# A change to a kernel

A Trainium2 kernel in raw Bass. Each change is traced through the code before it is run; then its result is given, and at the end why.

## The inputs

From the reference program:

~~~python
D_MODEL = 1024
BATCH = 1
SEQ = 128
DEPTH = 1
DEC_BATCH = 1
DEC_SEQ = 256
PAST_LEN = 128
GRID_W = 64
D_MIX = D_MODEL
D_RNN = D_MIX // 2
D_FOURIER = D_MIX - D_RNN
RNN_HEADS = 8
RNN_HEAD_DIM = D_RNN // RNN_HEADS
CONV_W = 4
CONV_LEFT = 2
RG_C = 8.0
FOURIER_GROUPS = 4
FOURIER_GROUP_DIM = D_FOURIER // FOURIER_GROUPS
D_IN = 2 * D_RNN + D_FOURIER
N_GROUPS = 4
EXPERTS_PER_GROUP = 4
N_EXPERTS = N_GROUPS * EXPERTS_PER_GROUP
TOP_K = 2
D_EXPERT = D_MODEL // 2
ALPHA = (2.0 * DEPTH) ** 0.25
BETA = (8.0 * DEPTH) ** -0.25
LN_EPS = 1e-5
N_MOD = 6
kernel_name = "hybrid_rglru_fnet_hmoe_flow_step"
~~~

The reference program's inputs, by name, type and shape:

~~~text
x_prompt: float32 [1, 128, 1024]
x_sample: float32 [1, 256, 1024]
state_rglru: float32 [1, 1, 2, 512]
c: float32 [1, 1024]
c_ctx: float32 [1024]
ln_in_g: float32 [1024]
ln_in_b: float32 [1024]
w_ada: float32 [1, 1024, 6144]
b_ada: float32 [1, 6144]
w_in: float32 [1, 1024, 1536]
conv_w: float32 [1, 4, 512]
conv_b: float32 [1, 512]
rg_wa: float32 [1, 2, 8, 64, 64]
rg_ba: float32 [1, 2, 512]
rg_wi: float32 [1, 2, 8, 64, 64]
rg_bi: float32 [1, 2, 512]
rg_lam: float32 [1, 2, 512]
fn_w: float32 [1, 4, 128, 128]
fn_b: float32 [1, 512]
w_out: float32 [1, 1024, 1024]
ln1_g: float32 [1, 1024]
ln1_b: float32 [1, 1024]
router_g_w: float32 [1, 1024, 4]
router_g_b: float32 [1, 4]
router_e_w: float32 [1, 1024, 16]
router_e_b: float32 [1, 16]
ex_w_gate: float32 [1, 16, 1024, 512]
ex_w_up: float32 [1, 16, 1024, 512]
ex_w_down: float32 [1, 16, 512, 1024]
ln2_g: float32 [1, 1024]
ln2_b: float32 [1, 1024]
~~~

## The kernel

This version passes the check below. Parts that the changes do not touch are left out, as marked.

~~~python
from contextlib import ExitStack
import numpy as np
import concourse.bass as bass
from concourse import mybir
F32 = mybir.dt.float32
F32R = mybir.dt.float32r
BF16 = mybir.dt.bfloat16
FP16 = mybir.dt.float16
I32 = mybir.dt.int32
ALU = mybir.AluOpType
ACT = mybir.ActivationFunctionType
AX = mybir.AxisListType
P = 128
D = 1024
KD = D // P
SEQ = 128
LAT = 256
TOK = SEQ + LAT
NT = TOK // P
# ... lines 20 to 22 left out
NE = 16
# ... lines 24 to 43 left out
PASSES = 1 + -(-(TOK - CAP) // P)
NSLOT = 2 * TOK
ST = NSLOT // P
# ... lines 47 to 51 left out
C_ID = 0
# ... lines 53 to 57 left out
C_TOK = C_SEG + 3 * NE
C_IOTA = C_TOK + NT
NCONST = C_IOTA + NSLOT
# ... lines 61 to 66 left out
def constants():
# ... lines 68 to 92 left out
    f[:, F_LAT:F_LAT + 2 * LAT] = np.concatenate([co[:P], np.concatenate([co[P:P + 1], -si[1:P]])], axis=1)
    q = D // 4
# ... lines 95 to 97 left out
    pos = np.concatenate([np.sin(r), np.cos(r), np.sin(k), np.cos(k)], axis=-1).astype(np.float32)
    return c, f, pos
def build(nc, t):
    ctx = ExitStack()
    with ctx:
        def sem(name):
            return ctx.enter_context(nc.semaphore(name))
        def at(name, off, shape, dt=F32):
            return nc.alloc_sbuf_tensor_at(name, shape, dt, offset=off)
# ... lines 107 to 110 left out
        xn = at("xn", o, [P, NT, D])
        o += NT * D * 4
# ... lines 113 to 118 left out
        cst = keep("cst", [P, NCONST])
# ... lines 120 to 122 left out
        tok16 = keep("tok16", [P, NT], BF16)
# ... lines 124 to 130 left out
        selR = at("selR", mrow0, [P, 2, TOK], F32R)
        assert mrow0 + 2 * TOK * 4 <= place[0]
# ... lines 133 to 138 left out
        pw = keep("pw", [P, 2, NT])
# ... lines 140 to 145 left out
        cnt = keep("cnt", [P, 1 + NE + PASSES * NE + ST], I32)
        slot_tok = cnt[:, 1 + NE + PASSES * NE:]
# ... lines 148 to 152 left out
        rs = keep("rs", [P, 12, NT])
        seltmp = at("seltmp", router0, [P, TOK])
        A0 = place[0]
# ... lines 156 to 174 stand in the diff
        hTs = at("hTs", A0 + 38912, [P, KF, P])
        selT = [at("selT0", A0 + 40960, [P, TOK], F32R), at("selT1", A0 + 70016, [P, TOK], F32R)]
        y12 = at("y12", A0 + 43008, [P, NT, D])
        yh = at("yh", A0, [P, D], F32R)
        yl = at("yl", A0 + 4096, [P, D], F32R)
        yh2 = at("yh2", A0 + 30720, [P, D], F32R)
        yl2 = at("yl2", A0 + 34816, [P, D], F32R)
        gsum = at("gsum", A0 + 26624, [P, D])
        ztmp = at("ztmp", base + (3 * LAST - 1) % SLOTS * RB, [P, NT, D])
        ring.append(at("ring6", rows0 + 4 * D * 4, [P, UNIT]))
        g2r = at("g2r", rows0 + 4 * D * 4, [P, 2, D])
        ln2 = at("ln2", rows0 + 6 * D * 4, [P, 2, D])
        hT = at("hT", B0, [P, KD, W])
        mixT = at("mixT", B0 + 6272, [P, CR, TOK])
        rtmp = at("rtmp", B0 + KD * W * 4, [P, 2, W])
        assert KD * W * 4 + 2 * W * 4 <= RB and 6272 + CR * TOK * 4 <= KD * W * 4
        assert B0 + KD * W * 4 + 2 * W * 4 <= rows0
        o = rows0
        gr = at("gr", o, [P, CR, W]); o += CR * W * 4
        xf = at("xf", o, [P, FG, W]); o += FG * W * 4
        Z = at("Z", o, [P, 2, TOK]); o += 2 * TOK * 4
# ... lines 196 to 201 left out
        rows = at("rows", rows0, [P, 8, D])
        o = A0
        gtmp = at("gtmp", o, [P, 3, 4, W])
        pos = at("pos", o, [P, 2, D])
        o += max(3 * 4 * W * 4, 2 * D * 4)
        xc = at("xc", o, [P, CR, W]); o += CR * W * 4
        xpad = at("xpad", o, [P, CR, XW + 1])
        fold = at("fold", o, [P, FG, TOK]); o += CR * (XW + 1) * 4
        lnin = at("lnin", o, [P, 2, D])
        wbd = at("wbd", o, [P, 16, P]); o += 16 * P * 4
        assert o <= B0, (o, B0)
        yfs = at("yfs", B0, [P, CR, TOK])
        assert CR * TOK * 4 <= 6272
        rowA = at("rowA", B0 + 2 * RB, [P, P])
        rowB = at("rowB", B0 + 2 * RB + P * 4, [P, P])
        PS = ctx.enter_context(nc.psum_tensor("PS", [P, 8, 512], F32))
        s = {n: sem(n) for n in (
            "const_in iota_in rowA_in rowB_in lnin_in wbd_in smallw_in ln1_in ln2_in rtr_in cols_ps "
            "cols_sb cond_done zeroed ln_xhat xT_ps xT_sb mrow_sb modT_ps mod_sb h_done win_ps win_sb "
            "conv_done gate_ps gate_act rec_v mult_done q_done ta_done sq_done scan_done gelu_t gelu_th "
            "gelu_done yr_done maps_ps maps_sb fold_done z_ps z_sb f_ps yf_sb row_ps row_sb mix_ps "
# ... lines 223 to 229 stand in the diff
            "g2_ps g2_sb fin_done wrow_ps wrow_sb wsum_a wsum_b p_ps z_done "
            "out_done var_done root_done mom_mean mom_sq").split()}
        pos_in = [sem(f"pos_in{i}") for i in range(NT - 1)]
        x_in = [sem(f"x_in{i}") for i in range(NT)]
        xg_in = [sem(f"xg_in{n}") for n in range(ST)]
# ... lines 235 to 248 left out
        p1_units = ([(ada, SH1 * D), (ada, SC1 * D), (win, 0), (ada, SH1 * D + 512), (ada, SC1 * D + 512)]
                    + [(win, 1024), (win, 512)]
                    + [(ada, G1 * D), (ada, G1 * D + 512), (ada, SH2 * D), (ada, SH2 * D + 512),
                       (ada, SC2 * D), (ada, SC2 * D + 512)]
                    + [(wout, 0), (wout, 512)] + [(ada, G2 * D), (ada, G2 * D + 512)])
# ... lines 254 to 281 left out
        def tokens_of(eng, e):
            return eng.value_load(cnt[0:1, 1 + e:2 + e], min_val=0, max_val=TOK)
# ... lines 284 to 288 left out
        def most_of(eng):
            return eng.value_load(cnt[0:1, 0:1], min_val=0, max_val=TOK)
# ... lines 291 to 304 left out
        def _(sp):
            for i in range(NT):
                tokens = t["x_prompt"][0] if i == 0 else t["x_sample"][0, (i - 1) * P:i * P]
                sp.dma_start(xn[:, i, :], tokens).then_inc(x_in[i], 16)
                if i > 0:
                    sp.dma_start(pos[:, i - 1, :], t["pos"][(i - 1) * P:i * P]).then_inc(pos_in[i - 1], 16)
            for u, (src, c0) in enumerate(p1_units):
                if u >= RING:
                    sp.wait_ge(s["p1_used"], used_before.get(u, u + 1 - RING))
                if u == 15:
                    sp.wait_ge(s["sc2_in"], 16)
                    sp.wait_ge(s["sh2_in"], 16)
                    sp.wait_ge(s["ln1_in"], 32)
                sp.dma_start(unit3(ring[(u + 1) % RING]), src[:, :, c0:c0 + 512]).then_inc(ring_in[(u + 1) % RING], 16)
                if u == 6:
                    sp.wait_ge(s["zeroed"], 1)
                    for gi, n in enumerate(("rg_wa", "rg_wi")):
                        for h in range(2):
                            sp.dma_start(wbd[64 * h:64 * h + 64, 8 * gi:8 * gi + 8, 64 * h:64 * h + 64],
                                         t[n][0].rearrange("d (c q) i j -> q i (d c) j", q=2)[h]).then_inc(s["wbd_in"], 16)
                    sp.dma_start(fnw[:, :, :], t["fn_w"][0].rearrange("g i j -> i g j")).then_inc(s["smallw_in"], 16)
                    sp.dma_start(dft[:, :], t["dft"]).then_inc(s["smallw_in"], 16)
                if u == 12:
                    sp.dma_start(cst[:, C_IOTA:], t["const"][:, C_IOTA:]).then_inc(s["iota_in"], 16)
            for v, e, j in order:
                if v < RING:
# ... lines 331 to 337 stand in the diff
            sp.wait_ge(s["unit_used"], NU - SLOTS + 1)
            for r, n in enumerate(("ln2_g", "ln2_b")):
                sp.dma_start(ln2[:, r, :], t[n].partition_broadcast(P)).then_inc(s["ln2_in"], 16)
            sp.wait_ge(s["route_done"], 1)
            most = most_of(sp)
            def again(k, pb, e):
                sp.wait_ge(s["ov_acc"], k * NT + 1)
                for j in range(3):
                    sp.dma_start(unit3(ring[j], D if j == 2 else 512),
                                 experts[j][:, bass.ds(e, 1)].rearrange("p a k n -> p (a k) n")).then_inc(s["ov_in"], 16)
            overflow(sp, most, again)
            for i in range(NT):
                sp.wait_ge(s["fin_done"], i + 1)
                dst = t["y_prompt"][0] if i == 0 else t["y_sample"][0, (i - 1) * P:i * P]
                sp.dma_start(dst, y12[:, i, :]).then_inc(s["out_done"], 16)
            sp.wait_ge(s["out_done"], 16 * NT)
        @block.scalar
        def _(act):
            n_step = [0]
# ... lines 357 to 360 left out
            def link(ins):
                n_step[0] += 1
                ins.then_inc(s["act_step"], 1)
                act.wait_ge(s["act_step"], n_step[0])
            act.dma_start(rowA[0:NA, :], t["colsA"]).then_inc(s["rowA_in"], 16)
            act.dma_start(cst[:, 0:C_IOTA], t["const"][:, 0:C_IOTA]).then_inc(s["const_in"], 16)
# ... lines 367 to 372 left out
            n_step[0] += 1
            act.wait_ge(s["act_step"], n_step[0])
            act.activation(spl[:, 1, :], spl[:, 0, :], ACT.Exp, scale=-1.0).then_inc(s["cond_done"], 1)
            def ada_rows(g):
                act.wait_ge(s["p1_used"], ADA_COUNT[ADA_GROUPS[g][-1]])
                need(act, "modT_ps", g)
                act.copy(mrow[:, :], PS[:, ADA_BANK[g], :]).then_inc(s["mrow_sb"], 1)
            def x_cols(i):
                if i == 0:
                    act.wait_ge(s["zeroed"], 3)
                for hf in range(2):
                    act.wait_ge(s["xT_ps"], 2 * i + hf + 1)
                    act.copy(hT[:, 4 * hf:4 * hf + 4, TC[i]:TC[i] + P],
# ... lines 386 to 416 left out
            for w in range(12):
# ... lines 418 to 425 left out
                if w < 4:
                    act.copy(xpad[:, c, 2:2 + W], src).then_inc(s["win_sb"], 1)
                elif w < 8:
                    act.copy(xf[:, c, :], src).then_inc(s["win_sb"], 1)
                else:
                    act.copy(gr[:, c, :], src).then_inc(s["win_sb"], 1)
# ... lines 432 to 435 left out
                if w == 8:
                    act.wait_ge(s["maps_ps"], 1)
                    act.copy(maps[:, :, :], PS[:, 6:8, :]).then_inc(s["maps_sb"], 1)
            def z_copy(g):
# ... lines 440 to 442 left out
                act.copy(Z[:, g % 2, :], PS[:, 6 + g % 2, 0:TOK]).then_inc(s["z_sb"], 1)
# ... lines 444 to 449 left out
            act.copy(tri_ones[:, :, :], dft[:, F_TRI:].rearrange("p (a n) -> p a n", n=P)).then_inc(s["tri_done"], 1)
            act.copy(tok16[:, :], cst[:, C_TOK:C_TOK + NT]).then_inc(s["tok_done"], 1)
            ada_rows(3)
            act.wait_ge(s["gelu_t"], CR)
            act.activation(xf[:, :, :], xf[:, :, :], ACT.Tanh, scale=float(np.sqrt(2 / np.pi))).then_inc(s["gelu_th"], 1)
# ... lines 455 to 458 left out
            act.copy(mrow[0:KD, 0:2 * P], PS[0:KD, 6, 0:2 * P]).then_inc(s["row_sb"], 1)
# ... lines 460 to 466 left out
            act.copy(mrow[0:KD, :], PS[0:KD, 6, :]).then_inc(s["row_sb"], 1)
# ... lines 468 to 479 left out
            def h2_copies(i):
                act.wait_ge(s["h2T_ps"], i + 1)
                act.copy(h2T[:, :, i * P:(i + 1) * P], PS[:, 2 * i:2 * i + 2, :].rearrange("p a (k n) -> p (a k) n", n=P))\
                    .then_inc(s["h2T_sb"], 1)
            def h2_store(i):
                act.wait_ge(s["h2_done"], i + 1)
                act.dma_start(t["h2_rows"][i * P:(i + 1) * P], tts[i]).then_inc(s["h2_out"], 16)
            def logit_copies(i):
                act.wait_ge(s["lgp_ps"], i + 1)
                act.copy(mrow[:, i * P:(i + 1) * P], PS[:, 6 + i % 2, i * P:(i + 1) * P]).then_inc(s["lgp_sb"], 1)
# ... lines 490 to 501 left out
            act.wait_ge(s["lg_ps"], 1)
            act.wait_ge(s["iota_in"], 16)
            act.copy(iota16[:, :], cst[:, C_IOTA:C_IOTA + NSLOT]).then_inc(s["tok_done"], 1)
            ada_rows(5)
            counts = {}
            def x_in(e):
                n = counts[e] = tokens_of(act, e)
                off = act.value_load(cnt[0:1, 1 + NE + e:2 + NE + e], min_val=0, max_val=NSLOT)
                dst = xs[e % 2]
                if e == 1:
                    act.wait_ge(s["xg_sb"], 4)
                    act.wait_ge(s["tail0"], 1)
                if e >= 2:
                    act.wait_ge(s["xg_sb"], ST)
                    used(act, unit(e - 2, 1))
                def few():
                    act.copy(dst[:, 0:KD // 2, 0:HALF], xTa[:, :, bass.ds(off, HALF)])
                    act.copy(dst[:, KD // 2:, 0:HALF], xTb[:, :, bass.ds(off, HALF)]).then_inc(s["xs_ready"], 1)
                def many():
                    act.copy(dst[:, 0:KD // 2, 0:CAP], xTa[:, :, bass.ds(off, CAP)])
                    act.copy(dst[:, KD // 2:, 0:CAP], xTb[:, :, bass.ds(off, CAP)]).then_inc(s["xs_ready"], 1)
# ... lines 523 to 541 stand in the diff
                fork(act, counts[e],
                     lambda: act.activation(sg[:, 0:FE // 2], PS[:, 0, 0:FE // 2], ACT.Tanh, scale=0.5)
                     .then_inc(s["sg_done"], 1),
                     lambda: act.activation(sg[:, 0:MF], PS[:, 0, 0:MF], ACT.Tanh, scale=0.5).then_inc(s["sg_done"], 1))
            def hid_out(e):
# ... lines 547 to 549 left out
                fork(act, counts[e],
                     lambda: act.copy(hTs[:, 0:2, :], PS[:, 2, 0:2 * P].rearrange("p (c n) -> p c n", n=P))
                     .then_inc(s["hts_done"], 1),
                     lambda: act.copy(hTs[:, 0:3, :], PS[:, 2, 0:3 * P].rearrange("p (c n) -> p c n", n=P))
                     .then_inc(s["hts_done"], 1))
            def y_out(e):
# ... lines 556 to 566 left out
                if e < LAST - 1:
                    def many():
                        act.copy(dst[:, 0:512], PS[:, 3, :])
                        parted([cst[:, C_PAR + q:C_PAR + q + 1] for q in range(2)])
                    fork(act, counts[e], lambda: act.copy(dst[:, 0:512], PS[:, 3, :]).then_inc(s["yh_done"], 1), many)
# ... lines 572 to 578 left out
                fork(act, counts[e],
                     lambda: act.activation(dst[:, 0:512], PS[:, yb, :], ACT.Copy, scale=w).then_inc(s["yh_done"], 1),
                     many)
# ... lines 582 to 589 stand in the diff
                    used(act, unit(NE - 2, 0))
                act.wait_ge(s["g2_ps"], n + 1)
                act.copy(g2r[:, n // 2, (n % 2) * 512:(n % 2 + 1) * 512], PS[:, 7, :]).then_inc(s["g2_sb"], 1)
            for e in range(NE):
                if e + 1 < NE:
                    gate_tanh(e + 1)
                if e == 0:
                    rows_in(4)
                if e == G2_AT:
                    g2_copy(0)
                if e in (WROW_AT, WROW_AT + 1):
                    act.wait_ge(s["wrow_ps"], e - WROW_AT + 1)
                    act.copy(wrow[:, e - WROW_AT, :], PS[:, 7, 0:TOK]).then_inc(s["wrow_sb"], 1)
                if e < LAST:
                    hid_out(e)
                if e == 0:
                    rows_in(5)
                if e == LAST - 1:
                    act.activation(small[:, 4:5], cst[:, 0:1], ACT.Sqrt)
# ... lines 609 to 619 left out
            def again(k, pb, e):
                off = act.value_load(cnt[0:1, bass.ds(pb * NE + e + 1 + NE, 1)], min_val=0, max_val=NSLOT)
                act.wait_ge(s["ov_acc"], k * NT + 1)
                act.copy(xs[0][:, 0:KD // 2, :], xTa[:, :, bass.ds(off, P)])
                act.copy(xs[0][:, KD // 2:, :], xTb[:, :, bass.ds(off, P)]).then_inc(s["ov_xs"], 1)
# ... lines 625 to 627 left out
                act.copy(hTs[:, :, :], PS[:, 2, :].rearrange("p (c n) -> p c n", n=P)).then_inc(s["ov_hts"], 1)
                act.wait_ge(s["ov_y"], k + 1)
                act.copy(yh[:, :], PS[:, 3:5, :].rearrange("p a n -> p (a n)")).then_inc(s["ov_yh"], 1)
            def moments(i):
                act.wait_ge(s["z_done"], i + 1)
                need(act, "mom_sq", i)
                act.activation(stat[:, i, 1:2], stat[:, i, 0:1], ACT.Copy, scale=-1.0 / D).then_inc(s["mom_mean"], 1)
# ... lines 635 to 646 left out
        def _(dve):
            n_step = [0]
            n_norm = [0]
            def step(ins):
                n_step[0] += 1
                ins.then_inc(s["dve_step"], 1)
            def link(ins):
                step(ins)
                dve.wait_ge(s["dve_step"], n_step[0])
            def norm_var(x, st):
                step(dve.bn_stats(st[:, 0:6], x[:, 0:512]))
# ... lines 658 to 707 left out
            def mod_out(n):
                c0 = ADA[n][0] * KD + 4 * ADA[n][1]
                g = GROUP_OF[n]
                size, m = 2 * len(ADA_GROUPS[g]), n - ADA_GROUPS[g][0]
                if m == 0:
                    dve.wait_ge(s["modT_ps"], g + 1)
                    need(dve, "mod_sb", n)
                    link(dve.tensor_reduce(msum[:, :, 0:size],
                                           PS[:, COLS_BANK[g], :].rearrange("p (q j r) -> p q r j", j=4, r=32)[:, :, 0:size, :],
                                           AX.X, ALU.add))
                dve.tensor_tensor(modT[:, c0:c0 + 4, :], msum[:, :, 2 * m:2 * m + 2],
                                  cols[:, A_BADA + c0:A_BADA + c0 + 4].unsqueeze(2).broadcast_to([P, 4, 2]),
                                  ALU.add).then_inc(s["mod_sb"], 1)
# ... lines 721 to 756 left out
            def folds():
# ... lines 758 to 768 left out
                dve.wait_ge(s["dve_step"], n_step[0])
# ... lines 770 to 780 left out
            for b in range(2):
# ... lines 782 to 797 left out
                for it in range(4 * b, 4 * b + 4):
# ... lines 799 to 809 left out
                    dve.wait_ge(s["dve_step"], n_step[0])
# ... lines 811 to 821 left out
            for c in range(CR):
# ... lines 823 to 827 left out
                dve.wait_ge(s["dve_step"], n_step[0])
# ... lines 829 to 850 left out
            dve.wait_ge(s["dve_step"], n_step[0])
# ... lines 852 to 857 left out
            def x1_shift(i):
                x = xn[:, i, :]
                dve.wait_ge(s["dve_step"], n_step[0])
                dve.scalar_tensor_tensor(out=x, in0=x, scalar=stat[:, i, 13:14], in1=rows[:, 7, :],
                                         op0=ALU.mult, op1=ALU.add).then_inc(s["x1_done"], 1)
            for i in range(NT):
# ... lines 864 to 885 left out
                step(dve.scalar_tensor_tensor(out=m, in0=x, scalar=stat[:, i, 12:13], in1=rows[:, 2 + q, :],
# ... lines 887 to 893 left out
            dve.wait_ge(s["lg_ps"], 1)
            dve.wait_ge(s["rtr_in"], 64)
            link(dve.tensor_tensor(lg[:, :, :], PS[:, 0, 0:NT * 20].rearrange("p (i n) -> p i n", n=20),
                                   rb[:, :].unsqueeze(1).broadcast_to([P, NT, 20]), ALU.add))
            def wide(v, n):
                return v.unsqueeze(2).broadcast_to([P, NT, n])
# ... lines 900 to 905 left out
            def first_max(x, mx, oh):
                link(dve.tensor_reduce(mx, fours(x), AX.X, ALU.max))
                link(dve.tensor_tensor(fours(oh), fours(x), mx.unsqueeze(2).broadcast_to([P, NB5, EPG]), ALU.is_equal))
                link(dve.tensor_tensor_scan(seen, cst[:, C_BLK:C_LG], oh, 0.0, ALU.mult, ALU.add))
                link(dve.scalar_tensor_tensor(out=oh, in0=seen, scalar=1.0, in1=oh, op0=ALU.is_equal, op1=ALU.mult))
# ... lines 911 to 919 left out
            chosen = og.unsqueeze(3).broadcast_to([P, NT, NG, EPG])
# ... lines 921 to 923 left out
            step(dve.tensor_tensor(by_group(marks16[:, :, :]), by_group(rt[:, 0]), chosen, ALU.mult))
            link(dve.tensor_tensor(by_group(both), by_group(rt[:, 0]), chosen, ALU.mult))
            link(dve.tensor_tensor_scan(rt[:, 3].rearrange("p i e -> p (i e)"), cst[:, C_SEG:C_SEG + NT * NE],
                                        both.rearrange("p i e -> p (i e)"), 0.0, ALU.mult, ALU.add))
            dve.tensor_tensor(before16[:, :, :], rt[:, 3], both, ALU.subtract).then_inc(s["assign_done"], 1)
            step(dve.tensor_tensor(by_group(oh1), blocks(first)[:, :, 1:, :], chosen, ALU.mult))
            step(dve.tensor_tensor(by_group(oh2), blocks(second)[:, :, 1:, :], chosen, ALU.mult))
            def exponents():
                m5 = mx1.rearrange("p (i g) -> p i g", g=5)
                step(dve.tensor_tensor(rt[:, 5, :, 0:NG], lg[:, :, 0:NG], wide(m5[:, :, 0], NG), ALU.subtract))
# ... lines 934 to 938 left out
            dve.wait_ge(s["dve_step"], n_step[0])
            place_ps = PS[:, 1, 0:NT * NE].rearrange("p (i e) -> p i e", e=NE)
            step(dve.tensor_tensor(rt[:, 3], place_ps, oh1, ALU.mult))
            step(dve.tensor_tensor(rt[:, 4], place_ps, oh2, ALU.mult))
            step(dve.tensor_copy(totoff[:, :, :], PS[:, 1, NT * NE:(NT + 2) * NE].rearrange("p (a e) -> p a e", e=NE)))
            dve.wait_ge(s["dve_step"], n_step[0] - 1)
            step(dve.tensor_reduce(pw[:, 0, :], rt[:, 3], AX.X, ALU.add))
# ... lines 946 to 955 stand in the diff
            for q in range(2):
# ... lines 957 to 963 stand in the diff
            step(dve.tensor_copy(cnt[:, 1:1 + NE], tot))
            for pb in range(PASSES):
                step(dve.tensor_scalar(cnt[:, 1 + NE + pb * NE:1 + NE + (pb + 1) * NE], off,
                                       float(CAP + (pb - 1) * P if pb else 0),
# ... lines 968 to 977 stand in the diff
                row = cst[:, C_ROW + q:C_ROW + q + 1]
                link(dve.tensor_scalar(io[:, q, :], off, row, 1.0, ALU.add, ALU.add))
                link(dve.scalar_tensor_tensor(out=io[:, q, :], in0=tot, scalar=row, in1=io[:, q, :], op0=ALU.is_gt,
                                              op1=ALU.mult))
                dve.tensor_scalar(io[:, q, :], io[:, q, :], -1.0, None, ALU.add).then_inc(s["io_done"], 1)
# ... lines 983 to 985 left out
            link(dve.tensor_tensor(rs[:, 6, :], rs[:, 6, :], rs[:, 7, :], ALU.mult))
            link(dve.reciprocal(wk[:, 0, :], rs[:, 6, :]))
            link(dve.tensor_tensor(wk[:, 1, :], wk[:, 0, :], rs[:, 5, :], ALU.mult))
# ... lines 989 to 994 stand in the diff
                dve.wait_ge(s["sg_done"], e + 1)
                fork(dve, counts[e],
                     lambda: dve.scalar_tensor_tensor(out=sg[:, 0:FE // 2], in0=sg[:, 0:FE // 2], scalar=1.0,
# ... lines 998 to 1010 left out
                                                      op0=ALU.mult, op1=ALU.mult).then_inc(s["hid_done"], 1))
            def choose(e):
                if e == 0:
# ... lines 1014 to 1020 stand in the diff
                def first_rows():
                    dve.tensor_scalar(seltmp[:, :], Prow[:, 0, :], io[:, 0, e:e + 1], None, ALU.is_equal)\
                        .then_inc(s["selA2"], 1)
                    dve.wait_ge(s["selA2"], e + 1)
                    dve.scalar_tensor_tensor(out=selT[e % 2][:, :], in0=Prow[:, 1, :], scalar=io[:, 0, e:e + 1],
                                             in1=seltmp[:, :], op0=ALU.is_equal, op1=ALU.add).then_inc(s["selT_done"], 1)
# ... lines 1027 to 1029 left out
                def many():
                    dve.tensor_scalar(seltmp[:, :], Prow[:, 0, :], io[:, 1, e:e + 1], None, ALU.is_equal)\
                        .then_inc(s["selB"], 1)
                    dve.wait_ge(s["selB"], 2 * e + 1)
                    dve.scalar_tensor_tensor(out=selR[:, e % 2, :], in0=Prow[:, 1, :], scalar=io[:, 1, e:e + 1],
                                             in1=seltmp[:, :], op0=ALU.is_equal, op1=ALU.add).then_inc(s["selB"], 1)
# ... lines 1036 to 1038 left out
            def row_weights(e):
# ... lines 1040 to 1042 left out
                def weight_sum(q, name, before):
                    for c in range(2):
                        dve.scalar_tensor_tensor(out=seltmp[:, :], in0=Prow[:, c, :], scalar=io[:, q, e:e + 1],
                                                 in1=wrow[:, c, :], op0=ALU.is_equal, op1=ALU.mult,
# ... lines 1047 to 1052 left out
                def many():
                    n = 4 * (e - LAST + 1)
                    weight_sum(1, "wrem", n)
                    for q in range(2):
                        dve.scalar_tensor_tensor(out=wl[:, e % 2, 1 + q:2 + q], in0=wacc[:, 0:1], scalar=wacc[:, 1:2],
                                                 in1=cst[:, C_PAR + q:C_PAR + q + 1], op0=ALU.add, op1=ALU.mult)\
# ... lines 1059 to 1064 left out
            def y_low(e):
# ... lines 1066 to 1073 left out
                def many():
                    first_half()
                    for q in range(2):
                        part = slice(512 + 256 * q, 768 + 256 * q)
                        scale = cst[:, C_PAR + q:C_PAR + q + 1] if e < LAST - 1 else wl[:, e % 2, 1 + q:2 + q]
# ... lines 1079 to 1135 left out
            def again(k, pb, e):
# ... lines 1137 to 1144 left out
                dve.tensor_scalar(seltmp[:, :], Prow[:, 0, :], row, None, ALU.is_equal).then_inc(s["ov_selA"], 1)
                dve.wait_ge(s["ov_selA"], k + 1)
                dve.scalar_tensor_tensor(out=selT[0][:, :], in0=Prow[:, 1, :], scalar=row,
                                         in1=seltmp[:, :], op0=ALU.is_equal, op1=ALU.add).then_inc(s["ov_sel"], 1)
# ... lines 1149 to 1159 left out
            def spread(i):
                st, m = stat[:, i, :], y12[:, i, :]
                step(dve.scalar_tensor_tensor(out=m, in0=m, scalar=st[:, 12:13], in1=ln2[:, 0, :],
# ... lines 1163 to 1170 left out
            def variance(i):
                st = stat[:, i, :]
                dve.wait_ge(s["mom_sq"], i + 1)
                dve.tensor_scalar(st[:, 13:14], st[:, 2:3], 1.0 / D, LN_EPS, ALU.mult, ALU.add).then_inc(s["var_done"], 1)
            def settle(i):
                st, m = stat[:, i, :], y12[:, i, :]
                step(dve.scalar_tensor_tensor(out=m, in0=m, scalar=st[:, 1:2], in1=ln2[:, 0, :],
# ... lines 1178 to 1182 left out
            started = n_step[0], n_norm[0]
# ... lines 1184 to 1193 left out
            n_step[0], n_norm[0] = started
# ... lines 1195 to 1202 left out
        def _(pool):
            n_step = [0]
            def link(ins):
                n_step[0] += 1
                ins.then_inc(s["pool_step"], 1)
                pool.wait_ge(s["pool_step"], n_step[0])
# ... lines 1209 to 1223 left out
            pool.memset(wr[:, :, NG + NE:], 0.0).then_inc(s["wr_zero"], 1)
            pool.dma_start(wr[:, :, 0:NG], t["router_g_w"][0].rearrange("(k p) n -> p k n", p=P)).then_inc(s["rtr_in"], 16)
            pool.dma_start(wr[:, :, NG:NG + NE], t["router_e_w"][0].rearrange("(k p) n -> p k n", p=P)).then_inc(s["rtr_in"], 16)
            pool.dma_start(rb[:, 0:NG], t["router_g_b"].partition_broadcast(P)).then_inc(s["rtr_in"], 16)
# ... lines 1228 to 1241 stand in the diff
            ident = cst[:, C_ID:C_ID + P]
            pe.wait_ge(s["const_in"], 16)
            pe.wait_ge(s["rowA_in"], 16)
            pe.transpose(PS[:, 0, 0:NA], rowA[0:NA, :], cst[0:NA, C_ID:C_ID + NA])
            pe.wait_ge(s["rowB_in"], 16)
            pe.transpose(PS[:, 0, NA:NA + NB], rowB[0:NB, :], cst[0:NB, C_ID:C_ID + NB]).then_inc(s["cols_ps"], 1)
# ... lines 1248 to 1261 left out
            def ada_cols(g):
                if g > 1:
                    pe.wait_ge(s["mod_sb"], ADA_GROUPS[g][0])
                pe.wait_ge(s["mrow_sb"], g + 1)
                if g == 1:
                    pe.wait_ge(s["xT_sb"], 6)
                for q in range(4):
                    mm = pe.transpose(PS[:, COLS_BANK[g], q * P:(q + 1) * P], mrow[:, q * P:(q + 1) * P], ident)
                mm.then_inc(s["modT_ps"], 1)
            pe.wait_ge(s["cond_done"], 6)
            def x_cols(i):
# ... lines 1273 to 1275 left out
                for k in range(KD):
                    mm = pe.transpose(PS[:, 2 * i + k // 4, (k % 4) * P:(k % 4 + 1) * P], xn[:, i, k * P:(k + 1) * P], ident)
# ... lines 1278 to 1283 left out
            ada_cols(0)
            ada_sums(1, 1)
            ada_cols(1)
# ... lines 1287 to 1372 left out
            pe.transpose(PS[0:8, 5, 0:P], stin[:, 0:8], ident).then_inc(s["st_ps"], 1)
# ... lines 1374 to 1376 left out
            for i in range(NT):
                for h in range(2):
# ... lines 1379 to 1382 left out
                    for n, c in enumerate((4, 5, 6, 7, 0, 1, 2, 3)):
# ... lines 1384 to 1392 left out
                        if n == 3 and (i, h) == (0, 0):
                            pe.wait_ge(s["mod_sb"], 6)
                            for q in range(2):
                                mm = pe.transpose(PS[0:KD, 6, q * P:(q + 1) * P], modT[:, G1 * KD:(G1 + 1) * KD, q], ident)
                            mm.then_inc(s["row_ps"], 1)
                            ada_cols(4)
                        if n == KD - 1 and (i, h) == (0, 0):
                            pe.wait_ge(s["mod2_done"], 1)
                            pe.wait_ge(s["row_sb"], 1)
                            for m, (j, q) in enumerate(((SH2, 0), (SH2, 1), (SC2, 0), (SC2, 1))):
                                mm = pe.transpose(PS[0:KD, 6, m * P:(m + 1) * P], modT[:, j * KD:(j + 1) * KD, q], ident)
                            mm.then_inc(s["row_ps"], 1)
            def h2_cols(i):
                pe.wait_ge(s["h2_done"], i + 1)
                for k in range(KD):
                    mm = pe.transpose(PS[:, 2 * i + k // 4, (k % 4) * P:(k % 4 + 1) * P], tts[i][:, k * P:(k + 1) * P], ident)
                mm.then_inc(s["h2T_ps"], 1)
            def logit_parts(i):
# ... lines 1411 to 1415 left out
                mm.then_inc(s["lgp_ps"], 1)
            def logits(i):
                pe.wait_ge(s["lgp_sb"], i + 1)
                return pe.matmul(PS[:, 0, 20 * i:20 * i + 20], mrow[:, i * P:(i + 1) * P], cst[:, C_LG:C_LG + 20],
# ... lines 1420 to 1424 left out
            pe.wait_ge(s["wr_zero"], 1)
# ... lines 1426 to 1431 left out
            logits(2).then_inc(s["lg_ps"], 1)
# ... lines 1433 to 1443 left out
                                       start=False, stop=(j == NT - 1))
            mm.then_inc(s["rank_ps"], 1)
            ada_sums(11, 16)
# ... lines 1447 to 1453 stand in the diff
                pe.wait_ge(xg_in[n], 16)
                if n == 1:
                    pe.wait_ge(s["mod_sb"], 12)
                if n >= 2:
                    pe.wait_ge(s["xg_sb"], n - 1)
                for k in range(KD):
# ... lines 1460 to 1481 stand in the diff
                if j == 0:
                    counts[e] = tokens_of(pe, e)
                    need(pe, "silu_done", e)
                    pe.wait_ge(s["xs_ready"], e + 1)
# ... lines 1486 to 1488 left out
                w, x = weights(v), xs[e % 2]
# ... lines 1490 to 1505 left out
            def turn(e):
                pe.wait_ge(s["hid_done"], e + 1)
                need(pe, "hts_done", e)
                if e == 0:
                    pe.wait_ge(s["prow_sb"], 1)
                def tiles(n):
                    for c in range(n):
                        mm = pe.transpose(PS[:, 2, c * P:(c + 1) * P], hid[:, c * P:(c + 1) * P], ident)
                    mm.then_inc(s["ht_ps"], 1)
                fork(pe, counts[e], lambda: tiles(2), lambda: tiles(3))
            def project_out(e):
# ... lines 1517 to 1522 left out
                w = weights(v, D)
# ... lines 1524 to 1570 left out
            def weight_row(q):
                if q:
                    pe.wait_ge(s["wrow_sb"], q)
                pe.wait_ge(s["comb_done"], 1)
                for i in range(NT):
                    mm = pe.matmul(PS[:, 7, i * P:(i + 1) * P], wk[:, q, i:i + 1].broadcast_to([P, P]), ident,
                                   start=True, stop=True)
                mm.then_inc(s["wrow_ps"], 1)
            def g2_row(n):
# ... lines 1580 to 1582 left out
                for k in range(KF):
                    mm = pe.matmul(PS[:, 7, k * P:(k + 1) * P],
                                   modT[:, G2 * KD + 4 * (n % 2) + k, n // 2:n // 2 + 1].broadcast_to([P, P]), ident,
                                   start=True, stop=True)
# ... lines 1587 to 1594 stand in the diff
                if e == 0:
                    x_rows(4)
                if e:
# ... lines 1598 to 1606 left out
                if e == 0:
                    x_rows(5)
# ... lines 1609 to 1626 left out
            def again(k, pb, e):
                pe.wait_ge(s["ov_xs"], k + 1)
                pe.wait_ge(s["ov_in"], k * 48 + 48)
                for j in range(2):
                    w = unit3(ring[j])
                    for c in range(KD):
                        mm = pe.matmul(PS[:, j, :], xs[0][:, c, :], w[:, c, :], start=(c == 0), stop=(c == KD - 1))
                    mm.then_inc(s["ov_u" if j else "ov_g"], 1)
                pe.wait_ge(s["ov_hid"], k + 1)
                for c in range(KF):
                    mm = pe.transpose(PS[:, 2, c * P:(c + 1) * P], hid[:, c * P:(c + 1) * P], ident)
                mm.then_inc(s["ov_ht"], 1)
                pe.wait_ge(s["ov_hts"], k + 1)
                w = unit3(ring[2], D)
# ... lines 1641 to 1659 left out
def kernel(**inputs):
# ... lines 1661 to 1679 left out
    t["h2_rows"] = nc.dram_tensor("h2_rows", (TOK, D), F32, kind="Internal").ap()
# ... lines 1681 to 1683 left out
~~~

## The check

Each version is built for the chip and then run in the instruction-level simulator with its race detector on. The run must end, and the outputs must be finite and agree with the reference within bounds. A version can fail by a data race, a semaphore race, a deadlock, NaN or inf, wrong values, a read of memory that it has not written, or a refusal by the build. The simulator fills memory that was never written with NaN and refuses most reads of bytes that still belong to an earlier tile.

## Change 1, to the kernel above

~~~diff
--- before.py
+++ after.py
@@ -156,19 +156,20 @@
         tts3 = at("tts3", A0 + 6144, [P, NT, D])
         tts = [tts3[:, i, :] for i in range(NT)]
         h2T = at("h2T", A0 + 18432, [P, KD, TOK])
-        xg = [at(f"xg{n}", A0 + 30720 + n * D * 4, [P, D]) for n in range(ST)]
+        xg = {n: at(f"xg{n}", A0 + 30720 + (n if n > 1 else 0) * D * 4, [P, D]) for n in range(1, ST)}
         B0 = A0 + 39296
         rows0 = A0 + 55296
         wrow = cst[:, C_IOTA:C_IOTA + NSLOT].rearrange("p (q n) -> p q n", q=2)
         end = rows0 + 8 * D * 4
         assert end <= base + nc.sbuf_bytes_remaining
-        sel = at("sel", A0, [P, 2, NT, NSLOT], BF16)
+        sel = at("sel", rows0, [P, 2, NT, NSLOT], BF16)
         strow = at("strow", A0, [P, P])
+        sel0 = at("sel0", A0 + 512, [P, 2, NT, P])
         Prow = at("Prow", A0 + 9216, [P, 2, TOK])
         xTa = at("xTa", A0 + 12288, [P, KD // 2, XCOL])
         xTb = at("xTb", rows0, [P, KD // 2, XCOL])
         assert 12288 + KD // 2 * XCOL * 4 <= 26624 and KD // 2 * XCOL * 4 <= 16384
-        iota16 = at("iota16", A0 + 26624, [P, NSLOT], FP16)
+        iota16 = at("iota16", A0 + 30720, [P, NSLOT], FP16)
         xs = [at("xs0", A0 + 26624, [P, KD, P]), at("xs1", A0 + 30720, [P, KD, P])]
         sg = at("sg", A0 + 34816, [P, FE])
         hid = at("hid", A0 + 36864, [P, FE])
@@ -223,7 +224,7 @@
             "gated g1_out g1_in mod2_out sc2_in sh2_in "
             "x1_done h2_done h2_out mod2_done h2T_ps h2T_sb lg_ps assign_done rank_ps route_done "
             "pos_pool selB wrem p1_used state_done st_ps st_row st_out tri_done dve_step act_step pool_step "
-            "pw_done sel_done tok_done idx_ps idx_sb prow_ps prow_sb xg_ps xg_sb tail0 lgp_ps lgp_sb wr_zero io_done comb_done "
+            "pw_done sel0_done x0_ps sel_done tok_done idx_ps idx_sb prow_ps prow_sb xg_ps xg_sb tail0 lgp_ps lgp_sb wr_zero io_done comb_done "
             "unit_used xs_ready sg_done silu_done hid_done ht_ps hts_done yh_done yl_done selA2 selT_done "
             "c_ps acc_done main_done ov_in ov_xs ov_g ov_u ov_sg ov_silu ov_hid ov_ht ov_hts ov_y ov_yh "
             "ov_yl ov_selA ov_sel ov_c ov_part ov_acc "
@@ -331,7 +332,7 @@
                     sp.wait_ge(s["p1_used"], NP1 + 1 - RING + v)
                 elif v < SLOTS:
                     sp.wait_ge(s["x1_done"], NT)
-                    sp.wait_ge(xg_in[2], 16)
+                    sp.wait_ge(xg_in[3], 16)
                 else:
                     sp.wait_ge(s["unit_used"], v - SLOTS + 1)
                 sp.dma_start(weights(v, D if j == 2 else 512), experts[j][:, e]).then_inc(ring_in[v % SLOTS], 16)
@@ -523,19 +524,21 @@
                 fork(act, n, few, many)
             def rows_in(n):
                 b = 4 + 2 * (n % 2)
-                act.wait_ge(s["xg_ps"], n + 1)
-                if n == 0:
-                    act.copy(xs[0][:, :, :], PS[:, b:b + 2, :].rearrange("p a (k n) -> p (a k) n", n=P)).then_inc(s["xs_ready"], 1)
+                if n:
+                    act.wait_ge(s["xg_ps"], n)
+                else:
+                    act.wait_ge(s["h2_out"], 16 * NT)
+                    act.wait_ge(s["x0_ps"], 1)
+                    act.copy(xs[0][:, 0:KD // 2, :], PS[:, b, :].rearrange("p (k n) -> p k n", n=P))
+                    act.wait_ge(s["x0_ps"], 2)
+                    act.copy(xs[0][:, KD // 2:, :], PS[:, b + 1, :].rearrange("p (k n) -> p k n", n=P)).then_inc(s["xs_ready"], 1)
+                    act.wait_ge(s["idx_ps"], 1)
                 act.copy(xTa[:, :, n * P:(n + 1) * P], PS[:, b, :].rearrange("p (k n) -> p k n", n=P))
                 act.copy(xTb[:, :, n * P:(n + 1) * P], PS[:, b + 1, :].rearrange("p (k n) -> p k n", n=P)).then_inc(s["xg_sb"], 1)
-            act.wait_ge(s["h2_out"], 16 * NT)
-            act.wait_ge(s["prow_ps"], 1)
-            act.copy(Prow[:, :, :], PS[:, 2:4, 0:TOK]).then_inc(s["prow_sb"], 1)
+            rows_in(0)
             act.wait_ge(s["assign_done"], 2)
             act.activation(rt[:, 6, :, 0:NG], rt[:, 5, :, 0:NG], ACT.Exp).then_inc(s["pos_pool"], 1)
             act.activation(rs[:, 5, :], rs[:, 4, :], ACT.Exp).then_inc(s["pos_pool"], 1)
-            for n in range(2):
-                rows_in(n)
             def gate_tanh(e):
                 used(act, unit(e, 0))
                 need(act, "hid_done", e)
@@ -582,8 +585,10 @@
             act.wait_ge(s["route_done"], 1)
             counts[0] = tokens_of(act, 0)
             gate_tanh(0)
-            rows_in(2)
-            rows_in(3)
+            act.wait_ge(s["prow_ps"], 1)
+            act.copy(Prow[:, :, :], PS[:, 2:4, 0:TOK]).then_inc(s["prow_sb"], 1)
+            for n in range(1, 4):
+                rows_in(n)
             x_in(1)
             def g2_copy(n):
                 if n == 0:
@@ -946,10 +951,14 @@
             step(dve.tensor_reduce(pw[:, 1, :], rt[:, 4], AX.X, ALU.add))
             dve.wait_ge(s["dve_step"], n_step[0])
             dve.nop().then_inc(s["pw_done"], 1)
-            def token_of_slots(n, m):
-                dve.wait_ge(s["idx_ps"], 2 if n else 1)
-                dve.tensor_scalar(slot_tok[:, n:m], PS[:, 2 if n else 1, 256 + n:256 + m], float(TOK // 2), None, ALU.add)\
-                    .then_inc(s["idx_sb"], 1)
+            dve.wait_ge(s["iota_in"], 16)
+            slots0 = cst[:, C_IOTA:C_IOTA + P]
+            for i in range(NT):
+                step(dve.tensor_scalar(sel0[:, 0, i, :], slots0, pw[:, 0, i:i + 1], None, ALU.is_equal))
+            for i in range(NT):
+                dve.wait_ge(s["dve_step"], n_step[0] - NT + 1 + i)
+                dve.scalar_tensor_tensor(out=sel0[:, 1, i, :], in0=slots0, scalar=pw[:, 1, i:i + 1], in1=sel0[:, 0, i, :],
+                                         op0=ALU.is_equal, op1=ALU.add).then_inc(s["sel0_done"], 1)
             dve.wait_ge(s["tok_done"], 2)
             dve.wait_ge(s["h2_out"], 16 * NT)
             dve.wait_ge(s["st_out"], 16)
@@ -957,7 +966,6 @@
                 for i in range(NT):
                     last = dve.tensor_scalar(sel[:, q, i, :], iota16[:, :], pw[:, q, i:i + 1], None, ALU.is_equal)
             last.then_inc(s["sel_done"], 1)
-            token_of_slots(0, 1)
             tot, off = totoff[:, 0, :], totoff[:, 1, :]
             link(dve.tensor_reduce(small[:, 0:1], tot, AX.X, ALU.max))
             step(dve.tensor_copy(cnt[:, 0:1], small[:, 0:1]))
@@ -968,10 +976,9 @@
                                        float(NSLOT), ALU.add, ALU.min))
             dve.wait_ge(s["dve_step"], n_step[0])
             dve.nop().then_inc(s["route_done"], 1)
-            token_of_slots(1, ST)
+            dve.wait_ge(s["idx_ps"], 1)
+            dve.tensor_scalar(slot_tok[:, 1:ST], PS[:, 2, 257:256 + ST], float(TOK // 2), None, ALU.add).then_inc(s["idx_sb"], 1)
             exponents()
-            for n in range(10, 12):
-                mod_out(n)
             x1_scale(2)
             x1_shift(2)
             for q in range(1 + PASSES):
@@ -989,6 +996,8 @@
             step(dve.tensor_tensor(rt[:, 3], oh1, wide(wk[:, 0, :], NE), ALU.mult))
             link(dve.tensor_tensor(rt[:, 4], oh2, wide(wk[:, 1, :], NE), ALU.mult))
             dve.tensor_tensor(comb[:, :, :], rt[:, 3], rt[:, 4], ALU.add).then_inc(s["comb_done"], 1)
+            for n in range(10, 12):
+                mod_out(n)
             counts = {}
             def silu(e):
                 counts[e] = tokens_of(dve, e)
@@ -1014,7 +1023,7 @@
                     dve.wait_ge(s["io_done"], 1 + PASSES)
                     dve.wait_ge(s["prow_sb"], 1)
                     dve.wait_ge(s["comb_done"], 1)
-                    dve.wait_ge(s["xg_ps"], ST)
+                    dve.wait_ge(s["xg_ps"], ST - 1)
                     dve.wait_ge(s["mod_sb"], 12)
                 need(dve, "selT_done", e)
                 need(dve, "c_ps", NT * (e - 1))
@@ -1228,14 +1237,14 @@
             pool.dma_start(rb[:, NG:], t["router_e_b"].partition_broadcast(P)).then_inc(s["rtr_in"], 16)
             pool.wait_ge(s["st_row"], 1)
             pool.dma_start(t["new_state"], strow[0:2 * CR, :]).then_inc(s["st_out"], 16)
-            pool.wait_ge(s["lg_ps"], 1)
             pool.wait_ge(s["h2_out"], 16 * NT)
+            pool.wait_ge(s["idx_sb"], 1)
+            for n in range(1, ST):
+                pool.indirect_dma_start(xg[n][:, :], None, t["h2_rows"][:, :],
+                                        bass.IndirectOffsetOnAxis(ap=slot_tok[:, n:n + 1], axis=0)).then_inc(xg_in[n], 16)
+            pool.wait_ge(s["x0_ps"], 2)
             pool.memset(xTa[:, :, NSLOT:], 0.0)
             pool.memset(xTb[:, :, NSLOT:], 0.0).then_inc(s["tail0"], 1)
-            for n in range(ST):
-                pool.wait_ge(s["idx_sb"], 2 if n else 1)
-                pool.indirect_dma_start(xg[n][:, :], None, t["h2_rows"][:, :],
-                                        bass.IndirectOffsetOnAxis(ap=slot_tok[:, n:n + 1], axis=0)).then_inc(xg_in[n], 16)
             pool.wait_ge(s["st_out"], 16)
         @block.tensor
         def _(pe):
@@ -1447,7 +1456,7 @@
             def token_ids(n):
                 for q in range(2):
                     for i in range(NT):
-                        mm = pe.matmul(PS[:, 2 if n else 1, 256 + n:257 + n], sel[:, q, i, n * P:(n + 1) * P], tok16[:, i:i + 1],
+                        mm = pe.matmul(PS[:, 2, 256 + n:257 + n], sel[:, q, i, n * P:(n + 1) * P], tok16[:, i:i + 1],
                                        start=(q == 0 and i == 0), stop=(q == 1 and i == NT - 1))
                 return mm
             def x_rows(n):
@@ -1460,22 +1469,26 @@
                     mm = pe.transpose(PS[:, 4 + 2 * (n % 2) + k // 4, (k % 4) * P:(k % 4 + 1) * P],
                                       xg[n][:, k * P:(k + 1) * P], ident)
                 mm.then_inc(s["xg_ps"], 1)
+            pe.wait_ge(s["sel0_done"], NT)
+            for k in range(KD):
+                for i in range(NT):
+                    mm = pe.matmul(PS[:, 4 + k // 4, (k % 4) * P:(k % 4 + 1) * P], tts[i][:, k * P:(k + 1) * P],
+                                   sel0[:, 1, i, :], start=(i == 0), stop=(i == NT - 1))
+                if k % 4 == 3:
+                    mm.then_inc(s["x0_ps"], 1)
             pe.wait_ge(s["tok_done"], 2)
             pe.wait_ge(s["sel_done"], 1)
-            token_ids(0).then_inc(s["idx_ps"], 1)
             for n in range(1, ST - 1):
                 token_ids(n)
             token_ids(ST - 1).then_inc(s["idx_ps"], 1)
-            ada_cols(5)
-            pe.wait_ge(s["pw_done"], 1)
-            pe.wait_ge(s["idx_sb"], 2)
-            for q in range(2):
-                for i in range(NT):
-                    mm = pe.matmul(PS[:, 2 + q, i * P:(i + 1) * P], pw[:, q, i:i + 1].broadcast_to([P, P]), ident,
-                                   start=True, stop=True)
-            mm.then_inc(s["prow_ps"], 1)
-            x_rows(0)
-            x_rows(1)
+            def slot_rows():
+                pe.wait_ge(s["pw_done"], 1)
+                pe.wait_ge(s["idx_sb"], 1)
+                for q in range(2):
+                    for i in range(NT):
+                        mm = pe.matmul(PS[:, 2 + q, i * P:(i + 1) * P], pw[:, q, i:i + 1].broadcast_to([P, P]), ident,
+                                       start=True, stop=True)
+                mm.then_inc(s["prow_ps"], 1)
             counts = {}
             def project_in(e, j):
                 v = unit(e, j)
@@ -1587,8 +1600,10 @@
                 mm.then_inc(s["g2_ps"], 1)
             pe.wait_ge(s["route_done"], 1)
             project_in(0, 0)
-            x_rows(2)
-            x_rows(3)
+            ada_cols(5)
+            slot_rows()
+            for n in range(1, 4):
+                x_rows(n)
             project_in(0, 1)
             for e in range(LAST):
                 project_in(e + 1, 0)
~~~

### Trace

1. Hunks in order.
   - Layout: `xg` becomes a dict for n=1..5, with xg1 at A0+30720. `sel` moves to rows0, `sel0` is new at A0+512, and `iota16` moves to A0+30720.
   - Semaphores: `sel0_done` and `x0_ps` are added.
   - SP: the wait for units below SLOTS uses `xg_in[3]`.
   - ACT: `rows_in` is rewritten. `rows_in(0)` comes before the Exps; the Prow copy and rows 1..3 come after `gate_tanh(0)`.
   - DVE: `sel0` is built from `cst` and `pw`. `idx_ps` and `idx_sb` now count to 1, `mod_out(10..11)` moves behind `comb_done`, and `choose` waits `xg_ps` 5.
   - Pool: gathers 1..5 precede the tail memsets, which wait `x0_ps` 2. The `lg_ps` wait is gone.
   - PE: 24 matmuls go into banks 4 and 5. Token ids go only to bank 2. `ada_cols(5)`, `slot_rows` and `x_rows(1..3)` follow `project_in(0, 0)`.

2. Sizes: TOK=384, NT=3, NSLOT=768, ST=6. `sel` is 2*3*768*2 = 9216 bytes, rows0..rows0+9216. `sel0` is 2*3*128*4 = 3072, A0+512..A0+3584. `strow` ends at A0+512 and tts3 starts at A0+6144, so `sel0` touches neither. xg1 is 30720..34816, xg2 38912..43008, and xg5 ends at 55296 = rows0. No total grows.

3. Does `sel` at rows0 overwrite live rows? It covers rows 0, 1 and a quarter of row 2. DVE waits `h2_out` 48 before writing, and the stores wait `h2_done`, so the row 2 reads are finished. `x1_shift(2)` still pending reads `rows[:, 7, :]`, at 28672 and above. The scale operand of `x1_scale` is left out, but the old xTb already covered the same low rows. Closed as far as printed.

4. Who overwrites `sel`? ACT writes xTb at rows0 only after `act.wait_ge(s["idx_ps"], 1)`. That increment rides on the last matmul of `token_ids(5)`, and TensorE completes matmuls in order. The Pool memset of the xTb tail waits `idx_sb` 1, which DVE gives after `idx_ps` 1. Both are ordered.

5. `sel0` on DVE: `slots0` is f32 columns 0..127 of the iota, after `iota_in` 16. `pw` is complete through the wait on `n_step[0]`. With n the count after three steps, the second loop waits n-2, n-1, n, which are the completions of `sel0[:, 0, 0..2]`. Three increments meet `wait_ge(s["sel0_done"], NT)`. `wrow` reuses the iota bytes only in the expert loop, after the DVE work. The values give one 1.0 per occupied slot, since a token's two positions differ.

6. The matmuls: `tts[i]` is [token, 128 features] stationary, and `sel0[:, 1, i, :]` is [token, 128 slots] moving, both f32. The output is [feature, slot], the same layout as the old transpose. For k=0 bank 4 columns 0..127, i=0 starts and i=2 stops. k=3 fills 384..511 and gives `x0_ps` 1; k=7 gives 2. Groups in a bank are sequential, so a `start` that clears the bank's bits, as the Trainium skill's PSUM page describes, harms no open group. ACT reads bank 4 after 1 while PE writes bank 5, and reads bank 5 after 2. No bank conflict there.

7. Are banks 4 and 5 free before k=0? `h2_cols(2)` used them. ACT copied them before the last logit copy, and PE waited `lgp_sb` 3. The question left is group 5's sums and columns, since `ada_cols(5)` no longer precedes this write and its `mrow_sb` 6 wait is gone. ADA_BANK and COLS_BANK are left out. `x_rows(1)` alone waits `mod_sb` 12 before banks 6 and 7, which points to the columns lying there. The old `x_rows(0)` wrote 4 and 5 without a `mod_sb` wait, so columns are not in 4 or 5. For the sums bank nothing printed settles it; a sums bank of 4 or 5 would race with the `mrow` copy.

8. tts lifetime: PE now reads it late. Prow (9216..12288) and xTa (from 12288) overlap it. ACT writes xTa and Prow after `x0_ps` 2 and `h2_out` 48. Pool's memset of the xTa tail waits `x0_ps` 2, which also covers the h2T readers that `lg_ps` covered. xs0 at 26624..30720 lies on h2T, whose matmuls preceded x0 in PE order.

9. `iota16` at 30720 against xg1: the gather waits `idx_sb` 1, which follows `sel_done` and so the last read. xs1 against xg1: `x_in(1)` waits `xg_sb` 4. sg and hid (34816..38912) no longer meet any xg buffer. hTs and selT0 meet xg2; ACT has passed `rows_in(2)`, and `choose` waits `xg_ps` 5, all five transposed groups.

10. Token ids: columns 257..261 of bank 2 are written for n=1..5, and DVE reads `257:256 + ST` = 257:262, five columns into `slot_tok[:, 1:6]`. Column 0 has no reader. `slot_rows` rewrites bank 2 after `idx_sb` 1.

11. Counts: `x_rows(1)` gives `xg_ps` 1 and `rows_in(1)` waits 1; n=5 waits 5. `x_rows(2)` reuses banks 4 and 5 after `xg_sb` 1, the end of `rows_in(0)`; `x_rows(3)` waits 2; `x_rows(5)` waits 4. xTa for n=0 is copied before the counted xTb copy, and ACT's queue is strict FIFO, the Trainium skill's TensorE page says.

12. Cycle hunt. `x_rows(1)` needs `mod_sb` 12, so DVE must pass `comb_done`. DVE needs the two Exps, which ACT issues after `rows_in(0)`. That needs x0 and token ids, which PE issues before `route_done`. `ada_cols(5)` needs `mrow_sb` 6 from ACT's earlier `ada_rows(5)`. ACT's `gate_tanh(0)` needs `project_in(0, 0)`, which needs `xs_ready` 1 from `rows_in(0)` and `route_done`, given before DVE waits `idx_ps`. ACT's Prow copy needs `slot_rows`, which needs only `idx_sb` 1. SP's wait on `xg_in[3]` depends on Pool, which needs `idx_sb` and `h2_out`. No cycle appears. `x_in(1)` needs `tail0`, free after `x0_ps` 2.

13. Does moving `mod_out` expose mrow? selR overlays mrow's area, and `choose` keeps `mod_sb` 12. The columns bank is protected by the same wait before `x_rows(1)`; `project_in(0, 0)` in bank 0 now precedes `ada_cols(5)`, harmless with columns in 6 or 7.

14. Weighing: every printed reuse is covered by a wait, and counts and shapes agree. The riskiest new access is the x0 matmul into banks 4 and 5 and its late read of `tts`. The read is closed by `act.wait_ge(s["x0_ps"], 2)` and Pool's `x0_ps` wait. The remaining doubt is the unprinted sums bank of group 5, where a data race would be the first failure. The forecast is a pass.

Verdict before the run: it passes the check (chance of passing: 76 in 100).

### Result

The version passed the check. It also gave the right result on a Trainium2 chip.

## Why change 1 passed

A near version read memory that it had not written, or went out of bounds:

~~~text
RuntimeError: Attempt to read data for sbuf tensor sg_104 (id: 61) accessed memory that's potentially conflicting with
  - xg1_90 (line 106, 
~~~

From that version to this one:

~~~diff
--- before.py
+++ after.py
@@ -157,5 +157,5 @@
         tts = [tts3[:, i, :] for i in range(NT)]
         h2T = at("h2T", A0 + 18432, [P, KD, TOK])
-        xg = [at(f"xg{n}", A0 + 30720 + n * D * 4, [P, D]) for n in range(ST)]
+        xg = {n: at(f"xg{n}", A0 + 30720 + (n if n > 1 else 0) * D * 4, [P, D]) for n in range(1, ST)}
         B0 = A0 + 39296
         rows0 = A0 + 55296
~~~

The easiest place to break is the memory of slot group 1's rows. The change moves `x_rows(1)` behind `project_in(0, 0)` on PE and `rows_in(1)` behind `gate_tanh(0)` on ACT. In the passing kernel `x_rows(1)` stood before `project_in(0, 0)`, so `xg1` was already read when the tanh wrote `sg`. Now `xg1` must stay alive while `sg` is in use.

The near version kept `A0 + 30720 + n * D * 4`, which puts `xg1` at A0+34816..38912, exactly over `sg` (34816..36864) and `hid` (36864..38912). Its run refused a read of `sg` as conflicting with `xg1`. The message names that pair. Nothing printed makes the tanh wait for `x_rows(1)` to read `xg1`.

The line `(n if n > 1 else 0) * D * 4` puts `xg1` at 30720..34816, ending where `sg` begins. The next user of those bytes is `xs1`, and `x_in(1)` comes after `rows_in(1)` and waits `xg_sb` 4. The former tenant `iota16` is last read before `sel_done`, and the gathers wait `idx_sb` 1, which follows it.

The rule is in the check's text: most reads of bytes that still belong to an earlier tile are refused.

The trace in hindsight. Step 9 decided it: "sg and hid (34816..38912) no longer meet any xg buffer", together with the waits for `iota16` and `xs1`. It did not spell out that the new order around `gate_tanh(0)` is what makes this necessary. One clause of step 12 is false: `slot_rows` does not need "only `idx_sb` 1", since it also waits `pw_done` 1 and stands behind `ada_cols(5)` in PE order. The conclusion stands, because DVE gives `pw_done` before it gives `idx_sb`, and the trace lists the `mrow_sb` 6 wait of `ada_cols(5)`. Step 7 left the sums bank of group 5 open and inferred the columns' place, because ADA_BANK and COLS_BANK are left out; steps 13 and 14 rest on it too. The checked run raised no race there, which settles that doubt for the simulator. The correct result on the chip is one observation and proves no ordering. Step 3 also rested on the left-out `x1_scale` operand.

To carry over. When a reorder makes a staging buffer outlive the first write of a buffer that shares its bytes, work out both byte ranges again and find the waits that guard the new place on both sides, the former tenant and the next.
